# A change to a kernel

A Trainium2 kernel in raw Bass. Each change is traced through the code before it is run; then its result is given, and at the end why.

## The inputs

From the reference program:

~~~python
D_MODEL = 1024
BATCH = 1
SEQ = 512
DEPTH = 1
DEC_BATCH = 1
DEC_SEQ = 64
PAST_LEN = 1024
CHUNK = 64
Q_BLOCK = 128
FOX_HEADS = D_MODEL // 128
FOX_DH = 64
DIFF_HEADS = D_MODEL // 256
DIFF_DH = 64
FOX_W = FOX_HEADS * FOX_DH
DIFF_W = DIFF_HEADS * 2 * DIFF_DH
MIX_W = FOX_W + DIFF_W
IN_W = 3 * FOX_W + FOX_HEADS + 3 * DIFF_W
REL_BUCKETS = 32
REL_MAX_DIST = 128
PEER_HEADS = 8
PEER_KEYS = 128
PEER_EXPERTS = PEER_KEYS * PEER_KEYS
PEER_QDIM = 256
PEER_TOPK = 16
PEER_BLOCK = 128
LN_EPS = 1e-5
NEG_INF = -1e30
DEEP_ALPHA = (2 * DEPTH) ** 0.25
DEEP_BETA = (8 * DEPTH) ** -0.25
kernel_name = "hybrid_fox_diffattn_peer_stream_step"
_drawn_inputs = setup_inputs
def setup_inputs(seed: int = 0) -> dict:
    key = jax.random.key(seed)
    ks = jax.random.split(key, 32)
    f32 = jnp.float32
    nrm = lambda k, shape, s=1.0: jax.random.normal(k, shape, f32) * s
    col_scale = jnp.concatenate([
        jnp.ones((2 * FOX_W,), f32), jnp.full((FOX_W,), DEEP_BETA, f32),
        jnp.ones((FOX_HEADS + 2 * DIFF_W,), f32), jnp.full((DIFF_W,), DEEP_BETA, f32)])
    return {
        "x_prompt": nrm(ks[0], (BATCH, SEQ, D_MODEL)),
        "x_sample": nrm(ks[1], (DEC_BATCH, DEC_SEQ, D_MODEL)),
        "cache_fox_k": nrm(ks[2], (DEPTH, DEC_BATCH, PAST_LEN, FOX_HEADS, FOX_DH)),
        "cache_fox_v": nrm(ks[3], (DEPTH, DEC_BATCH, PAST_LEN, FOX_HEADS, FOX_DH), DEEP_BETA),
        "cache_fox_logf": jax.nn.log_sigmoid(jax.random.uniform(ks[4], (DEPTH, DEC_BATCH, PAST_LEN, FOX_HEADS), f32, 1.0, 5.0)),
        "cache_diff_k": nrm(ks[5], (DEPTH, DEC_BATCH, PAST_LEN, DIFF_HEADS, 2 * DIFF_DH)),
        "cache_diff_v": nrm(ks[6], (DEPTH, DEC_BATCH, PAST_LEN, DIFF_HEADS, 2 * DIFF_DH), DEEP_BETA),
        "w_in": nrm(ks[7], (DEPTH, D_MODEL, IN_W), D_MODEL ** -0.5) * col_scale,
        "b_f": jax.random.uniform(ks[8], (DEPTH, FOX_HEADS), f32, 1.0, 4.0),
        "lam_q1": nrm(ks[9], (DEPTH, DIFF_DH), 0.1),
        "lam_k1": nrm(ks[10], (DEPTH, DIFF_DH), 0.1),
        "lam_q2": nrm(ks[11], (DEPTH, DIFF_DH), 0.1),
        "lam_k2": nrm(ks[12], (DEPTH, DIFF_DH), 0.1),
        "subln_g": 1.0 + nrm(ks[13], (DEPTH, 2 * DIFF_DH), 0.02),
        "w_out": nrm(ks[14], (DEPTH, MIX_W, D_MODEL), MIX_W ** -0.5 * DEEP_BETA),
        "rel_bias": nrm(ks[15], (REL_BUCKETS, DIFF_HEADS), 0.5),
        "ln1_g": 1.0 + nrm(ks[16], (DEPTH, D_MODEL), 0.02),
        "ln1_b": nrm(ks[17], (DEPTH, D_MODEL), 0.02),
        "ln2_g": 1.0 + nrm(ks[18], (DEPTH, D_MODEL), 0.02),
        "ln2_b": nrm(ks[19], (DEPTH, D_MODEL), 0.02),
        "peer_wq": nrm(ks[20], (DEPTH, D_MODEL, PEER_HEADS * PEER_QDIM), D_MODEL ** -0.5),
        "peer_subkeys": nrm(ks[21], (DEPTH, PEER_HEADS, 2, PEER_KEYS, PEER_QDIM // 2), (PEER_QDIM // 2) ** -0.5),
        "peer_u": nrm(ks[22], (DEPTH, PEER_EXPERTS, D_MODEL), D_MODEL ** -0.5),
        "peer_v": nrm(ks[23], (DEPTH, PEER_EXPERTS, D_MODEL), DEEP_BETA),
    }
def setup_inputs(seed=0):
    import zlib
    import numpy as np
    out = dict(_drawn_inputs(seed))
    spreads = {}
    factors = {'cache_fox_logf': 12.473,
     'lam_q1': 3.017,
     'lam_k1': 4.803,
     'subln_g': 2.709,
     'ln2_g': 8.337,
     'ln2_b': 8.215,
     'cache_fox_k': 2.668}
    for name, (base, spread) in spreads.items():
        noise = np.random.default_rng([zlib.crc32(name.encode()), seed]).standard_normal(out[name].shape)
        drawn = base * np.exp(spread * noise) if base else spread * noise
        out[name] = __import__('jax').numpy.asarray(drawn.astype(out[name].dtype))
    for name, factor in factors.items():
        out[name] = (out[name] * factor).astype(out[name].dtype)
    return out
~~~

## The kernel

This version passes the check below. Parts that the changes do not touch are left out, as marked.

~~~python
from contextlib import ExitStack
import math
import numpy as np
import concourse.bass as bass
from concourse import mybir
ALU = mybir.AluOpType
ACT = mybir.ActivationFunctionType
AX = mybir.AxisListType
F32 = mybir.dt.float32
U32 = mybir.dt.uint32
P = 128
D = 1024
KT = D // P
SEQ, DEC, PAST = 512, 64, 1024
NBP = SEQ // P
NB = NBP + 1
FOX_HEADS, DH = 8, 64
GROUPS = 8
MATS = 2 * GROUPS
SKEYS = PAST + P
QSCALE = DH ** -0.5
MASKED = -1e30 / QSCALE
HEADS, NKEYS, TOPK = 8, 128, 16
HALVES = 2 * HEADS
CAND = TOPK * TOPK
SLOTS = HEADS * TOPK
NEG_MAX = -3.0e38
EPS = 1e-5
ALPHA = 2.0 ** 0.25
LAM_INIT = 0.8 - 0.6 * math.exp(-0.3 * 0)
BUCKETS, MAX_DIST = 32, 128
REACH = PAST + P
FLEN = REACH + SEQ
TPL = 2 * SEQ - P
PROMPT_PART = (REACH - (SEQ - P) - (P - 1), TPL + P - 1, P)
SAMPLE_PART = (P - (DEC - 1), PAST + DEC + DEC - 1, DEC)
SETUP_ROWS = 4
FCH = FLEN // SETUP_ROWS
SMP = NBP
LAST = NB - 1
WRING = 5
HELD = 4
X_STEPS, O_STEPS, W_STEPS = 13, 14, HEADS + 2
H_STEPS, O0_STEPS = 6, 9
def parts_of(p):
    return ((0, 1), (1, 3), (3, 8)) if p == 0 else ((0, 4), (4, 8)) if p == SMP else ((0, 8),)
def t_plan(p):
    plan, ends = [], {h1: n for n, (_, h1) in enumerate(parts_of(p))}
    for r in range(HEADS + 1):
        plan += [("round", r, s) for s in range(4)]
        if r in ends:
            plan += [("decode", ends[r], s) for s in range(5)]
    return plan
PART_BASE = [sum(len(parts_of(q)) for q in range(p)) for p in range(NB + 1)]
def part_at(p, at):
    if p == SMP:
        return PART_BASE[NB]
    return PART_BASE[p] + 1 + next(n for n, (_, h1) in enumerate(parts_of(p)) if at < h1 * TOPK)
PART_STARTS = {(p, h0 * TOPK if p < SMP else 0) for p in range(NB) for h0, _ in parts_of(p)}
URING, VRING = 6, 6
U_MORE, V_MORE = ((368, 1), (450, 2)), ((360, 3), (442, 3))
D_MORE = ((444, 8),)
GRP = 4
MARKS = 16
DRING = 8
JSLOTS = NBP * SLOTS + DEC
U_LAG, H_LAG = 3, 2
D_LAG = U_LAG + H_LAG + GRP - 1
V_LAG = D_LAG + 3
V_AT = V_LAG - U_LAG
J_STEPS = JSLOTS + V_LAG
def part_of(k):
    return min(k // SLOTS, NBP)
def on_tensor(k):
    p = part_of(k)
    at = k - p * SLOTS
    if p == SMP:
        return True
    if at < 3:
        return False
    if 350 <= k < 404:
        return k % 2 == 0
    lo, hi = (52, 116) if p == SMP - 1 else (62, 122)
    return lo <= at < hi or k % 3 != 2
X_PSUM = 452
PE_COUNT = [0]
for _k in range(JSLOTS):
    PE_COUNT.append(PE_COUNT[-1] + on_tensor(_k))
def ring_plan(count, first, more):
    order, had, last, plan, n = list(range(first)), {}, {}, [], first
    more = dict(more)
    for k in range(count):
        if k in more:
            order = list(range(n, n + more[k])) + order
            n += more[k]
        b = order.pop(0)
        order.append(b)
        plan.append((b, last.get(b), had.get(b, 0)))
        last[b], had[b] = k, had.get(b, 0) + 1
    return plan
U_PLAN = ring_plan(JSLOTS, URING, U_MORE)
V_PLAN = ring_plan(JSLOTS, VRING, V_MORE)
D_PLAN = ring_plan(PE_COUNT[JSLOTS], DRING, [(PE_COUNT[k], n) for k, n in D_MORE])
U_BUFS, V_BUFS = (first + sum(n for _, n in more) for first, more in ((URING, U_MORE), (VRING, V_MORE)))
def nkeys(p):
    return SKEYS if p == SMP else (p + 1) * P
def rounds_of(p):
    t = nkeys(p) // P
    return [(c, min(4, t - c)) for c in range(0, t, 4)]
def a_steps(p):
    return 3 * (MATS - 1) + 8 if p == SMP else MATS + 5
T_ROUNDS = [MATS * len(rounds_of(p)) for p in range(NB)]
T_BASE = [sum(T_ROUNDS[:p]) for p in range(NB + 1)]
def spans():
    out = [("j", 0, J_STEPS, 0.0, float(J_STEPS))]
    for p in range(NB):
        if p == 0:
            x, a, o, w, t = (-100.0, -72.0), (-79.2, -45.0), (-45.0, -30.0), (-30.0, -20.0), (-27.3, 40.0)
            out.append(("h", 0, H_STEPS, -58.5, -46.0))
        elif p == SMP:
            x, a, o, w, t = (335.0, 361.0), (361.0, 415.0), (415.0, 429.0), (429.0, 445.0), (434.0, 500.0)
        else:
            x, a, o, w, t = ((p - 1) * SLOTS + np.array(((1, 22), (22, 54), (54, 65), (65, 81), (70, 122)) if p == 1 else ((-30, 6), (6, 46), (46, 60), (60, 78), (66, 121)))).astype(float)
        out += [("x", p, X_STEPS) + tuple(x), ("a", p, a_steps(p)) + tuple(a), ("o", p, O_STEPS if p else O0_STEPS) + tuple(o),
                ("w", p, W_STEPS) + tuple(w), ("t", p, len(t_plan(p))) + tuple(t)]
        end = float(min((p + 1) * SLOTS, JSLOTS) + V_LAG)
        late = 4.0 if p == SMP - 1 else 0.0
        out.append(("f", p, 1, end + 1.0 + late, end + 2.0 + late))
        rows = 445.0 if p == SMP - 2 else end + 4.0 + late if p > SMP - 2 else (p + 1) * SLOTS + 78.0
        out.append(("n", p, 2, rows, rows + 3.0))
    out.append(("c", 0, 2, 446.0, 452.0))
    return out
def weave(lanes):
    marks = []
    for name, p, steps, lo, hi in spans():
        marks += [(lo + (k + 0.5) * (hi - lo) / steps, name, p) for k in range(steps)]
    live = {}
    for _, name, p in sorted(marks):
        if name in lanes:
            if (name, p) not in live:
                live[name, p] = lanes[name](p)
            next(live[name, p])
    for lane in live.values():
        assert next(lane, None) is None
def x_tiles(p):
    return [("qk", i) for i in range(MATS)] + [("wv", i) for i in range(HELD, 8)]
def y_tiles(p):
    att = []
    if p == SMP:
        for g in range(GROUPS):
            att += [("ck", g), ("cv", g)]
    return att + [("wo", i) for i in range(KT)] + [("wq", i) for i in range(HALVES)]
STREAM = [(p,) + t for p in range(NB) for t in x_tiles(p) + y_tiles(p)]
WHERE = {t: n for n, t in enumerate(STREAM)}
def build(nc, a, o, scr):
    with ExitStack() as ctx:
        def sb(name, shape, dt=F32):
            return ctx.enter_context(nc.sbuf_tensor(name, shape, dt))
        def sem(name):
            return ctx.enter_context(nc.semaphore(name))
# ... lines 161 to 164 left out
        kv = sb("kv", [P, 2 * GROUPS * SEQ])
# ... lines 166 to 175 left out
        logit_p = [stage[:, n * SEQ:(n + 1) * SEQ] for n in range(3)]
        qh = logit_p
        y_sq = stage[:, 0:512]
        pT2 = [stage[:, 3 * SEQ + n * SEQ:3 * SEQ + (n + 1) * SEQ].rearrange("p (c q) -> p c q", q=P) for n in range(2)]
        mixT = stage[:, 3 * SEQ:3 * SEQ + D].rearrange("p (c q) -> p c q", q=P)
        mixT0 = x1[1][:, :].rearrange("p (c q) -> p c q", q=P)
        gt = stage[0:FOX_HEADS, 3 * SEQ:3 * SEQ + 6 * P].rearrange("p (c q) -> p c q", q=P)
        d_neg = sb("d_neg", [P, SKEYS])
        sc = sb("sc", [P, HALVES, NKEYS])
        sc_flat = sc[:, :, :].rearrange("p h n -> p (h n)")
        lam_v = x1[0][:, 0:4 * DH].rearrange("p (c n) -> p c n", n=DH)
        logit_s = [kv[:, n * SKEYS:(n + 1) * SKEYS] for n in range(2)]
        pT_s = kv[:, 2 * SKEYS:3 * SKEYS].rearrange("p (c q) -> p c q", q=P)
        kTs = kv[:, 3 * SKEYS:3 * SKEYS + D].rearrange("p (g q) -> p g q", q=P)
        vSs = kv[:, 3 * SKEYS + D:3 * SKEYS + 2 * D]
        late = 3 * SKEYS + 2 * D
        bias_s = [bias[:, 0:SKEYS], bias[:, SKEYS:2 * SKEYS], kv[:, late:late + SKEYS]]
        uflat = ubuf[:, :, :].rearrange("p r n -> p (r n)")
        vflat = vbuf[:, :, :].rearrange("p r n -> p (r n)")
        smask_tile = uflat[:, 0:SKEYS]
        row_stage = uflat[0:4, 2 * D:2 * D + FLEN]
        onehot_r = vflat[0:BUCKETS, 0:FLEN]
        relb = vflat[0:BUCKETS, 2 * D:2 * D + 4]
        diag = sb("diag", [P, DRING, P])
        u_buf = [ubuf[:, n, :] for n in range(URING)] + [held[:, 3, :]] + [wring[:, n, :] for n in (3, 4)]
        v_buf = [vbuf[:, n, :] for n in range(VRING)] + [held[:, n, :] for n in range(3)] + [wring[:, n, :] for n in range(3)]
        diags = [diag[:, n, :] for n in range(DRING)] + [xT[:, n, :] for n in range(KT)]
        ident = sb("ident", [P, P])
# ... lines 204 to 222 left out
        row_inv = sb("row_inv", [P, MATS])
# ... lines 224 to 240 left out
        acc = ctx.enter_context(nc.psum_tensor("acc", [P, D], F32))
        ps_s = ctx.enter_context(nc.psum_tensor("ps_s", [P, 3 * 512], F32))
        ps_t = ctx.enter_context(nc.psum_tensor("ps_t", [P, 512], F32))
        ps_o = ctx.enter_context(nc.psum_tensor("ps_o", [P, 2, 512], F32))
# ... lines 245 to 290 left out
        t_out = sem("t_out")
        o_done = sem("o_done")
        oA_out = sem("oA_out")
        oD_out = sem("oD_out")
# ... lines 295 to 339 left out
        def wait(eng, semaphore, value):
            if value > 0:
                eng.wait_ge(semaphore, value)
        class Chain:
            def __init__(self, eng, semaphore):
                self.eng, self.sem, self.n = eng, semaphore, 0
            def link(self, ins):
                self.n += 1
                ins.then_inc(self.sem, 1)
                self.eng.wait_ge(self.sem, self.n)
        def slot(p, kind, i):
            return wring[:, WHERE[(p, kind, i)] % WRING, :]
        def landed(pe, p, kind, i):
            n = WHERE[(p, kind, i)]
            pe.wait_ge(w_in[n % WRING], 16 * (n // WRING + 1))
            return wring[:, n % WRING, :]
        def on_scalar(m):
            return m < FOX_HEADS or m % 2 == 0
        def head_out(eng, p, m):
            if on_scalar(m):
                eng.wait_ge(oA_out, 12 * p + (m + 1 if m < FOX_HEADS else FOX_HEADS + (m - FOX_HEADS) // 2 + 1))
            else:
                eng.wait_ge(oD_out, 4 * p + (m - FOX_HEADS) // 2 + 1)
        def row_added(eng, k):
            if on_tensor(k):
                eng.wait_ge(vP_used, PE_COUNT[k + 1])
            else:
                eng.wait_ge(vD_used, k + 1 - PE_COUNT[k + 1])
        def keys_gone(eng):
            eng.wait_ge(o_done, MATS * SMP)
            eng.wait_ge(out_k, 16 * SMP)
            eng.wait_ge(out_v, 16 * SMP)
# ... lines 372 to 406 left out
        def sample_bias(sp, h):
            if h >= 2:
                sp.wait_ge(max_done, MATS * SMP + FOX_HEADS + 2 * (h - 1))
            _, n_, copies = SAMPLE_PART
            src = bass.AP(scr["srows"].tensor, h * copies * (n_ + 1) + copies - 1, [[n_, DEC], [1, PAST + DEC]])
            for r in (0, DEC):
                sp.dma_start(bias_s[1 + h % 2][r:r + DEC, 0:PAST + DEC], src).then_inc(sbias_in[h % 2], 16)
        def stores(sp, p):
            sp.wait_ge(k_out, 2 * (p + 1))
            kdst = o["k"][p * P:(p + 1) * P, :].rearrange("p (g q) -> p g q", q=P)
            if p == SMP:
                sp.dma_start(kdst[:, :, 0:DEC], kTs[:, :, 0:DEC]).then_inc(out_k, 16)
            else:
                sp.dma_start(kdst, kT[:, :, p * P:(p + 1) * P]).then_inc(out_k, 16)
            sp.wait_ge(v_out, 2 * (p + 1))
            if p == SMP:
                sp.dma_start(o["v"][p * P:p * P + DEC, :], vSs[0:DEC, :]).then_inc(out_v, 16)
            else:
                sp.dma_start(o["v"][p * P:(p + 1) * P, :], vS[:, p, :]).then_inc(out_v, 16)
# ... lines 426 to 442 left out
        def y_store(sp, p):
            frames = DEC if p == SMP else P
            sp.wait_ge(y_done, p + 1)
            sp.dma_start(o["y"][p * P:p * P + frames, :], y_acc[p % 2][0:frames, :]).then_inc(out_y[p % 2], 16)
        def norm_row(pe, row, banks):
            for hf, bank in enumerate(banks):
                last = pe.matmul(bank, ident[64:96, 64 + row:65 + row].broadcast_to([32, P]),
                                 d_neg[64:96, hf * 512:(hf + 1) * 512], start=True, stop=True)
            return last
        def bias_rows(pe, rows):
            pe.wait_ge(s_rel, 32)
            for c in rows:
                wait(pe, s_rowc, c - 1)
                pe.matmul(ps_s[0:4, c % 2 * 512:c % 2 * 512 + FCH], relb, onehot_r[:, c * FCH:(c + 1) * FCH], start=True, stop=True)\
                    .then_inc(s_row, 1)
        def x_tensor(pe, p):
            pe.wait_ge(xT_in, 16 * (p + 1))
            wait(pe, qh_out, HEADS * p)
            wait(pe, t_out, T_BASE[p])
            wait(pe, y_done, p - 2)
            for t in range(MATS):
                if t == (1 if p == 0 else 0):
# ... lines 465 to 482 left out
                    pe.wait_ge(held_in, 16 * HELD)
                w = (held[:, j, :] if j < HELD else landed(pe, p, "wv", j)).rearrange("p (c n) -> p c n", n=512)
                hf = j // 4
                if j % 4 == 0:
                    pe.wait_ge(k_out, 2 * p + hf + 1)
                for c in range(2):
                    k = 2 * (j % 4) + c
                    last = pe.matmul(ps_o[:, hf, :], xT[:, k, :], w[:, c, :], start=k == 0, stop=k == KT - 1)
                last.then_inc(v_done, 1)
                if j % 2:
                    yield
            yield
        def a_tensor(pe, p):
            sample, nk, rounds, tb = p == SMP, nkeys(p), rounds_of(p), T_BASE[p]
            nr = len(rounds)
            row0 = 32 if sample else 0
            logit = logit_s if sample else logit_p
            def scores(m):
                if not 0 <= m < MATS:
                    return
                g_, half, fox = m // 2, m % 2, m < FOX_HEADS
                ahead = 1 if sample else 2
                if m == 0:
                    pe.wait_ge(q_out, 4 * (p + 1))
                    pe.wait_ge(k_out, 2 * (p + 1))
                    pe.wait_ge(d_done, p + 1)
                    if p == 0:
                        pe.wait_ge(s_pad, 1)
                        pe.wait_ge(s_made, 6)
                        pe.wait_ge(ln_in, 16)
                    wait(pe, sc_out, HEADS * p)
                if m >= ahead:
                    pe.wait_ge(max_done, MATS * p + m - ahead + 1)
                if sample and m % 2 == 0:
                    landed(pe, p, "ck", g_)
                at = 0 if sample else m % 2 * 512
                for c in range(0, nk, 512):
                    n = min(512, nk - c)
                    dst = ps_s[:, at + c:at + c + n]
                    if not sample:
                        keys = kT[:, g_, c:c + n]
                    elif c < PAST:
                        keys = slot(p, "ck", g_)[:, c:c + n]
                    else:
                        keys = kTs[:, g_, 0:n]
                    last = pe.matmul(dst, q_pad[:, g_, half, :], keys, start=True, stop=not fox)
                    if fox:
                        last = pe.matmul(dst, ident[:, row0 + m:row0 + m + 1].broadcast_to([P, P]), d_neg[:, c:c + n],
                                         start=False, stop=True)
                last.then_inc(s_done, 1)
            def transposes(m, r):
                if not 0 <= m < MATS:
                    return
                if r == 0:
                    pe.wait_ge(exp_done, MATS * p + m + 1)
                c0, n = rounds[r]
                wait(pe, t_out, tb + nr * m + r)
                for j in range(n):
                    last = pe.transpose(ps_t[:, j * P:(j + 1) * P],
                                        logit[m % len(logit)][:, (c0 + j) * P:(c0 + j + 1) * P], ident[:, :])
                last.then_inc(t_done, 1)
            def attend(m):
                if not 0 <= m < MATS:
                    return
                g_ = m // 2
                pe.wait_ge(t_out, tb + nr * (m + 1))
                if m == 0:
                    pe.wait_ge(v_out, 2 * (p + 1))
                if m >= 2:
                    head_out(pe, p, m - 2)
                width = DH if m < FOX_HEADS else P
                col = m * DH if m < FOX_HEADS else g_ * P
                if sample and m % 2 == 0:
                    landed(pe, p, "cv", g_)
                for c in range(nk // P):
                    if not sample:
                        rhs = vS[:, c, col:col + width]
                    elif c < PAST // P:
                        base = c * P + (col - g_ * P)
                        rhs = slot(p, "cv", g_)[:, base:base + width]
                    else:
                        rhs = vSs[:, col:col + width]
                    lhs = pT_s[:, c, :] if sample else pT2[m % 2][:, c, :]
                    last = pe.matmul(ps_o[:, m % 2, 0:width], lhs, rhs, start=c == 0, stop=c == nk // P - 1)
                last.then_inc(o_done, 1)
            for t in range(a_steps(p)):
                if not sample:
                    scores(t)
                    transposes(t - 3, 0)
                    attend(t - 4)
                else:
                    m, r = t // 3, t % 3
                    if r == 0:
                        attend(m - 2)
                    transposes(m - 1, r)
                    if r == 0:
                        scores(m)
                yield
        def h_tensor(pe, _):
            pe.wait_ge(oA_out, FOX_HEADS)
            for c in range(4):
                last = pe.transpose(ps_s[:, D + c * P:D + (c + 1) * P], x1[0][:, c * P:(c + 1) * P], ident[:, :])
            last.then_inc(mixF_done, 1)
            yield
            yield
            pe.wait_ge(mixF_out, 1)
            for c in range(4):
                wo_tile(pe, 0, c, mixT0, acc_p)
                yield
        def wo_tile(pe, p, c, mix, sums):
            w = landed(pe, p, "wo", c)
            for hf in range(2):
                last = pe.matmul(sums[hf], mix[:, c, :], w[:, hf * 512:(hf + 1) * 512], start=c == 0, stop=c == KT - 1)
            last.then_inc(wo_done, 1)
            if c == 0:
                for k in range(KT):
                    pe.matmul(sums[k // 4][:, k % 4 * P:(k % 4 + 1) * P], xT[:, k, :], ident_a[:, :], start=False, stop=False)
        def o0_tensor(pe):
# ... lines 601 to 604 left out
            head_out(pe, 0, MATS - 1)
            norm_row(pe, 0, [ps_o[:, hf, :] for hf in range(2)]).then_inc(ln1_row, 1)
            yield
            pe.wait_ge(mix_done, 1)
# ... lines 609 to 629 left out
        def o_tensor(pe, p):
# ... lines 631 to 649 left out
            pe.wait_ge(attn_read, p)
            norm_row(pe, 1, [ps_o[:, hf, :] for hf in range(2)]).then_inc(ln1_row, 1)
            yield
            yield
# ... lines 654 to 660 left out
            def key_scores(h):
                pe.wait_ge(qh_out, HEADS * p + h + 1)
                if h >= 2:
                    pe.wait_ge(sc_out, HEADS * p + h - 1)
                for j in range(2):
                    last = pe.matmul(ps_s[:, h % 2 * 512 + j * P:h % 2 * 512 + (j + 1) * P], qh[h % 2][:, j * P:(j + 1) * P],
                                     sub_k[:, 2 * h + j, :], start=True, stop=True)
                last.then_inc(sc_done, 1)
# ... lines 669 to 684 left out
        def j_tensor(pe, _):
            for j in range(J_STEPS):
                v = j - V_LAG
                if v >= 0 and on_tensor(v):
# ... lines 689 to 694 left out
                    elif first:
                        wait(pe, acc_read, p)
                    pe.wait_ge(diag_done, n + 1)
                    b, _, nth = V_PLAN[v]
# ... lines 699 to 704 left out
        def n_tensor(pe, p):
            pe.wait_ge(sc_out, HEADS * min(p + 3, NB))
            pe.wait_ge(t_out, T_BASE[min(p + 3, NB)])
            wait(pe, y_done, p)
            if p >= SMP - 1:
                pe.wait_ge(u_used, SMP * SLOTS)
# ... lines 711 to 718 left out
        def x_scalar(act, p):
            for t in range(X_STEPS):
# ... lines 721 to 726 left out
                if t in (2, 4):
                    q = t // 2 - 1
                    act.wait_ge(qk_done, MATS * p + 4 * q + 4)
                    if q == 0:
                        wait(act, s_done, MATS * p)
                        if p == 0:
                            act.wait_ge(s_pad, 1)
                    for half in range(2):
                        r = slice(half * DH, (half + 1) * DH)
                        nc.scalar.copy(q_pad[r, 4 * q:4 * q + 4, half, :],
                                       ps_o[r, q, :].rearrange("p (g q) -> p g q", q=P)).then_inc(q_out, 1)
                if t in (10, 12):
                    hf = t // 2 - 5
# ... lines 740 to 742 left out
                    dst = vSs[:, hf * 512:(hf + 1) * 512] if p == SMP else vS[:, p, hf * 512:(hf + 1) * 512]
                    nc.scalar.copy(dst, ps_o[:, hf, :]).then_inc(v_out, 1)
                yield
        def a_scalar(act, p):
            sample, nk, rounds, tb = p == SMP, nkeys(p), rounds_of(p), T_BASE[p]
            nr = len(rounds)
            logit = logit_s if sample else logit_p
            mixed = x1[p % 3]
            def exps(m):
                if not 0 <= m < MATS:
                    return
                act.wait_ge(max_done, MATS * p + m + 1)
                rows = logit[m % len(logit)][:, 0:nk]
                nc.scalar.activation(rows, rows, ACT.Exp, scale=-1.0, bias=neg_max[:, m:m + 1], accum_out=row_sum[:, m:m + 1])\
                    .then_inc(exp_done, 1)
            def move_pT(m, r):
                if not 0 <= m < MATS:
                    return
                dst = pT_s if sample else pT2[m % 2]
                c0, n = rounds[r]
                if sample and r == 0 and m:
                    act.wait_ge(o_done, MATS * p + m)
                if not sample and m >= 2:
                    act.wait_ge(o_done, MATS * p + m - 1)
                act.wait_ge(t_done, tb + nr * m + r + 1)
                nc.scalar.copy(dst[:, c0:c0 + n, :], ps_t[:, 0:n * P].rearrange("p (c q) -> p c q", q=P)).then_inc(t_out, 1)
            def output(m):
                if not (0 <= m < MATS and on_scalar(m)):
                    return
                if m == 0 and p >= 3:
                    act.wait_ge(u_used, (p - 2) * SLOTS)
                    act.wait_ge(acc_made, p - 2)
                width = DH if m < FOX_HEADS else P
                col = m * DH if m < FOX_HEADS else m // 2 * P
                act.wait_ge(inv_done, MATS * p + m + 1)
                act.wait_ge(o_done, MATS * p + m + 1)
                nc.scalar.activation(mixed[:, col:col + width], ps_o[:, m % 2, 0:width], ACT.Copy,
                                     scale=row_inv[:, m:m + 1]).then_inc(oA_out, 1)
            for t in range(a_steps(p)):
                if not sample:
                    output(t - 5)
                    exps(t - 2)
                    move_pT(t - 3, 0)
                else:
                    m, r = t // 3, t % 3
                    if r == 1:
                        output(m - 2)
                    if r == 2:
                        exps(m)
                    move_pT(m - 1, r)
                yield
        def h_scalar(act, _):
            for t in range(H_STEPS):
                if t == 1:
                    act.wait_ge(mixF_done, 1)
                    nc.scalar.copy(mixT0[:, 0:4, :], ps_s[:, D:D + 512].rearrange("p (c q) -> p c q", q=P)).then_inc(mixF_out, 1)
                yield
        def o0_scalar(act):
            for t in range(O0_STEPS):
                if t == 0:
                    act.wait_ge(rms_v, 1)
                    nc.scalar.activation(ms4[:, 1, :], ms4[:, 0, :], ACT.Sqrt, scale=1.0 / P, bias=eps[:, 0:1]).then_inc(rms_r, 1)
                if t == 2:
                    act.wait_ge(mixT_done, 1)
                    nc.scalar.copy(mixT0[:, 4:KT, :], ps_s[:, 0:512].rearrange("p (c q) -> p c q", q=P)).then_inc(mixT_out, 1)
                if t == 4:
                    act.wait_ge(ln_v, 1)
                    nc.scalar.activation(rstd[:, 0:1], mv[:, 1:2], ACT.Sqrt, bias=eps[:, 0:1]).then_inc(ln_r, 1)
                if t in (7, 8):
                    act.wait_ge(x1T_half if t == 7 else x1T_done, 1)
                    if t == 7:
                        act.wait_ge(o_done, MATS)
                    hf = t - 7
                    last = nc.scalar.copy(mixT[:, 4 * hf:4 * hf + 4, :], ps_s[:, hf * 512:(hf + 1) * 512].rearrange("p (c q) -> p c q", q=P))
# ... lines 817 to 819 left out
        def o_scalar(act, p):
            for t in range(O_STEPS):
# ... lines 822 to 824 left out
                if t == 4:
                    act.wait_ge(mixT_done, p + 1)
                    act.wait_ge(o_done, MATS * (p + 1))
                    nc.scalar.copy(mixT[:, :, :], ps_s[:, 0:D].rearrange("p (c q) -> p c q", q=P)).then_inc(mixT_out, 1)
                if t == 8:
                    act.wait_ge(ln_v, p + 1)
                    nc.scalar.activation(rstd[:, 0:1], mv[:, 1:2], ACT.Sqrt, bias=eps[:, 0:1]).then_inc(ln_r, 1)
                if t == 13:
                    act.wait_ge(x1T_done, p + 1)
                    act.wait_ge(wo_done, KT * (p + 1))
                    nc.scalar.copy(mixT[:, :, :], ps_s[:, 0:D].rearrange("p (c q) -> p c q", q=P)).then_inc(x1T_out, 1)
                yield
        def w_scalar(act, p):
            for t in range(W_STEPS):
                h = t - 1
                if 0 <= h < HEADS:
                    act.wait_ge(qh_done, HALVES * p + 2 * h + 2)
                    if h >= 2:
                        act.wait_ge(sc_done, HEADS * p + h - 1)
                    nc.scalar.copy(qh[h % 2][:, 0:2 * P], ps_o[:, h % 2, 0:2 * P]).then_inc(qh_out, 1)
                h = t - 2
                if 0 <= h < HEADS:
                    act.wait_ge(sc_done, HEADS * p + h + 1)
                    if h == 0:
                        wait(act, pick_done, PART_BASE[p])
                    nc.scalar.copy(sc_flat[:, h * 2 * P:(h + 1) * 2 * P], ps_s[:, h % 2 * 512:h % 2 * 512 + 2 * P]).then_inc(sc_out, 1)
                yield
        def t_scalar(act, p):
            for kind, n, s in t_plan(p):
                if (kind, s) == ("decode", 0):
                    act.wait_ge(top_done, PART_BASE[p] + n + 1)
                    h0, h1 = parts_of(p)[n]
                    nc.scalar.activation(g_next[:, h0 * TOPK:h1 * TOPK], best_v[:, h0:h1, :].rearrange("p h k -> p (h k)"),
                                         ACT.Exp).then_inc(gexp_done, 1)
                yield
        def j_scalar(act, _):
            for j in range(J_STEPS):
                k = j - U_LAG - H_LAG
                if 0 <= k < JSLOTS and k % GRP == GRP - 1:
# ... lines 864 to 872 left out
                    if s >= MARKS:
                        wait(act, diag_done, PE_COUNT[k - MARKS + 1])
                        wait(act, vD_used, k - MARKS + 1 - PE_COUNT[k - MARKS + 1])
                    act.wait_ge(gelu_done, k // GRP + 1)
# ... lines 877 to 899 left out
        def f_scalar(act, p):
            act.wait_ge(ln2_v, p + 1)
            nc.scalar.activation(rstd2[:, p % 2, 0:1], mv2[:, p % 2, 1:2], ACT.Sqrt, bias=eps[:, 0:1]).then_inc(ln2_r, 1)
            yield
        def c_scalar(act, _):
            act.wait_ge(qh_out, HEADS * NB)
            act.wait_ge(x1_done, NB)
            for hf in range(2):
                nc.scalar.copy(ps_o[:, hf, :], x1[(SMP - 1) % 3][:, hf * 512:(hf + 1) * 512]).then_inc(x_copied, 1)
            yield
            act.wait_ge(sc_out, HEADS * NB)
            act.wait_ge(y_done, SMP - 1)
            for hf in range(2):
                nc.scalar.copy(ps_s[:, hf * 512:(hf + 1) * 512], x1[SMP % 3][:, hf * 512:(hf + 1) * 512]).then_inc(x_copied, 1)
            yield
        def x_vector(dve, p, chain):
# ... lines 916 to 918 left out
            for t in range(X_STEPS):
# ... lines 920 to 929 left out
                if t == 3:
                    dve.wait_ge(gate_e, p + 1)
                    nc.vector.tensor_scalar(u, e, 1.0, None, ALU.add).then_inc(gate_u, 1)
                if t == 5:
                    dve.wait_ge(gate_u, p + 1)
# ... lines 935 to 944 left out
                if t == 9:
                    dve.wait_ge(logf_done, p + 1)
                    if p == SMP:
# ... lines 948 to 952 left out
                        link(nc.vector.tensor_tensor_scan(dd, lf, lf, 0.0, ALU.add, ALU.bypass))
                        nc.vector.tensor_scalar(dd, dd, -1.0 / QSCALE, None, ALU.mult).then_inc(d_done, 1)
                    else:
                        wait(dve, s_done, MATS * p)
                        link(nc.vector.tensor_tensor_scan(d_cum[:, :], lf_row, lf_row, carry[:, 0:1], ALU.add, ALU.bypass))
                        link(nc.vector.tensor_copy(carry[:, :], d_cum[:, P - 1:P]))
                        nc.vector.tensor_scalar(d_neg[0:FOX_HEADS, p * P:(p + 1) * P], d_cum[:, :], -1.0 / QSCALE, None, ALU.mult)\
                            .then_inc(d_done, 1)
                if t in (6, 8):
# ... lines 962 to 965 left out
                    dst = kTs[:, 4 * q - 8:4 * q - 4, :] if p == SMP else kT[:, 4 * q - 8:4 * q - 4, p * P:(p + 1) * P]
                    nc.vector.tensor_copy(dst, ps_o[:, q % 2, :].rearrange("p (g q) -> p g q", q=P)).then_inc(k_out, 1)
                yield
        def a_vector(dve, p, chain):
# ... lines 970 to 973 left out
            def logits(m):
                if not 0 <= m < MATS:
                    return
                if m >= len(logit):
                    dve.wait_ge(t_done, tb + nr * (m - len(logit) + 1))
                if sample:
                    h = m // 2 - GROUPS // 2
                    bias_m = bias_s[0] if m < FOX_HEADS else bias_s[1 + h % 2]
                    if m >= FOX_HEADS:
                        dve.wait_ge(sbias_in[h % 2], 32 * (h // 2 + 1))
                else:
                    if m == 0:
                        wait(dve, sc_done, HEADS * p)
                        if p == 0:
                            dve.wait_ge(s_tin, 64)
                            dve.wait_ge(s_tmask, 3)
                    at = TPL - SEQ - p * P
                    bias_m = bias_p[:, 0 if m < FOX_HEADS else 1 + m // 2 - GROUPS // 2, at:at + nk]
                dve.wait_ge(s_done, MATS * p + m + 1)
                at = 0 if sample else m % 2 * 512
                nc.vector.tensor_tensor_reduce(out=logit[m % len(logit)][:, 0:nk], in0=ps_s[:, at:at + nk], in1=bias_m, scale=-QSCALE,
                                               scalar=3.0e38, op0=ALU.add, op1=ALU.min,
                                               accum_out=neg_max[:, m:m + 1]).then_inc(max_done, 1)
            def inverse(m):
                if not 0 <= m < MATS:
                    return
                dve.wait_ge(exp_done, MATS * p + m + 1)
                last = nc.vector.reciprocal(row_inv[:, m:m + 1], row_sum[:, m:m + 1])
                if not on_scalar(m):
                    link(last)
                    last = nc.vector.tensor_scalar(row_inv[:, m:m + 1], row_inv[:, m:m + 1], lam_s[:, 5:6], None, ALU.mult)
                last.then_inc(inv_done, 1)
            def merge(m):
                if not 0 <= m < MATS or on_scalar(m):
                    return
                dst = mixed[:, m // 2 * P:(m // 2 + 1) * P]
                dve.wait_ge(inv_done, MATS * p + m + 1)
                dve.wait_ge(o_done, MATS * p + m + 1)
                head_out(dve, p, m - 1)
                nc.vector.scalar_tensor_tensor(dst, ps_o[:, 1, 0:P], row_inv[:, m:m + 1], dst, ALU.mult, ALU.add)\
                    .then_inc(oD_out, 1)
            if sample:
                keys_gone(dve)
                dve.wait_ge(max_done, MATS * SMP)
                for n in (1, 2):
                    link(nc.vector.memset(bias_s[n][:, PAST + DEC:SKEYS], MASKED))
                dve.wait_ge(smask_in, 16)
            for t in range(a_steps(p)):
                if not sample:
                    logits(t - 1)
                    inverse(t - 3)
                    merge(t - 5)
                else:
                    m, r = t // 3, t % 3
                    if r == 0:
                        inverse(m - 1)
                    if r == 1:
                        logits(m)
                        merge(m - 2)
                yield
        def o0_vector(dve, chain):
            link, mixed = chain.link, x1[0]
            for t in range(O0_STEPS):
                if t == 0:
                    dve.wait_ge(oD_out, 4)
                    dve.wait_ge(oA_out, 12)
                    df = mixed[:, 512:D]
                    link(nc.vector.tensor_tensor(y_sq, df, df, ALU.mult))
                    nc.vector.tensor_reduce(ms4[:, 0, :], y_sq.rearrange("p (h n) -> p h n", h=4), AX.X, ALU.add).then_inc(rms_v, 1)
                    dve.wait_ge(rms_r, 1)
                    link(nc.vector.reciprocal(ms4[:, 2, :], ms4[:, 1, :]))
                    d4 = mixed[:, 512:D].rearrange("p (h n) -> p h n", h=4)
                    link(nc.vector.tensor_tensor(d4, d4, ms4[:, 2, :].unsqueeze(2).broadcast_to([P, 4, P]), ALU.mult))
                    nc.vector.tensor_tensor(d4, d4, subln[:, :].unsqueeze(1).broadcast_to([P, 4, P]), ALU.mult).then_inc(mix_done, 1)
                if t == 3:
                    dve.wait_ge(wo_done, KT)
                    for hf in range(2):
                        last = nc.vector.bn_stats(stats[:, hf, :], acc_p[hf])
                    link(last)
                    nc.vector.bn_aggr(mv[:, :], stats[:, :, :].rearrange("p a n -> p (a n)")).then_inc(ln_v, 1)
                if t == 5:
                    dve.wait_ge(ln_r, 1)
                    dve.wait_ge(ln1_row, 2)
                    link(nc.vector.reciprocal(rstd[:, 1:2], rstd[:, 0:1]))
                    for hf in range(2):
                        c = slice(hf * 512, (hf + 1) * 512)
                        link(nc.vector.tensor_scalar(mixed[:, c], acc_p[hf], mv[:, 0:1], rstd[:, 1:2], ALU.subtract, ALU.mult))
                        link(nc.vector.tensor_tensor(mixed[:, c], mixed[:, c], ps_o[:, hf, :], ALU.mult))
                        last = nc.vector.tensor_tensor(mixed[:, c], mixed[:, c], ps_s[:, 512 + hf * 512:D + hf * 512], ALU.add)
                        last.then_inc(x1_half if hf == 0 else x1_done, 1)
                yield
        def o_vector(dve, p, chain):
            link, mixed = chain.link, x1[p % 3]
            for t in range(O_STEPS):
                if t == 0:
# ... lines 1069 to 1071 left out
                    link(nc.vector.tensor_tensor(y_sq, df, df, ALU.mult))
                    nc.vector.tensor_reduce(ms4[:, 0, :], y_sq.rearrange("p (h n) -> p h n", h=4), AX.X, ALU.add).then_inc(rms_v, 1)
                if t == 2:
                    dve.wait_ge(rms_r, p + 1)
                    link(nc.vector.reciprocal(ms4[:, 2, :], ms4[:, 1, :]))
                    d4 = mixed[:, 512:D].rearrange("p (h n) -> p h n", h=4)
                    link(nc.vector.tensor_tensor(d4, d4, ms4[:, 2, :].unsqueeze(2).broadcast_to([P, 4, P]), ALU.mult))
                    nc.vector.tensor_tensor(d4, d4, subln[:, :].unsqueeze(1).broadcast_to([P, 4, P]), ALU.mult).then_inc(mix_done, 1)
                if t == 7:
                    dve.wait_ge(wo_done, KT * (p + 1))
# ... lines 1082 to 1085 left out
                if t == 9:
                    dve.wait_ge(ln_r, p + 1)
                    link(nc.vector.reciprocal(rstd[:, 1:2], rstd[:, 0:1]))
                    nc.vector.tensor_scalar(mixed[:, :], ps_o2, mv[:, 0:1], rstd[:, 1:2], ALU.subtract, ALU.mult).then_inc(attn_read, 1)
                    dve.wait_ge(attn_read, p)
                    dve.wait_ge(ln1_row, 2 * p + 1)
                    link(nc.vector.tensor_tensor(mixed[:, :], mixed[:, :], ps_s[:, 0:D], ALU.mult))
                if t == 11:
                    dve.wait_ge(ln1_row, 2 * p + 2)
                    nc.vector.tensor_tensor(mixed[:, :], mixed[:, :], ps_o2, ALU.add).then_inc(x1_done, 1)
                yield
        def t_vector(dve, p, chain):
# ... lines 1098 to 1103 left out
            def last_eight(h):
                return nc.vector.max_index(best_i[:, h, 8:16], best_v[:, h, 8:16], cand2[:, :])
# ... lines 1106 to 1145 left out
                def same(half):
                    link(nc.vector.tensor_tensor(oh3, pick[:, half, cols].unsqueeze(2).broadcast_to([P, nh * TOPK, TOPK]),
                                                 iota16[:, :].unsqueeze(1).broadcast_to([P, nh * TOPK, TOPK]), ALU.is_equal))
                def number(half):
                    link(nc.vector.tensor_tensor(oh4, oh4, ti[:, h0:h1, half, :].unsqueeze(2).broadcast_to([P, nh, TOPK, TOPK]),
                                                 ALU.mult))
# ... lines 1152 to 1233 left out
        def n_vector(dve, p, chain):
            link, y, n = chain.link, y_acc[p % 2], p % 2
            dve.wait_ge(ln2_r, p + 1)
            link(nc.vector.reciprocal(rstd2[:, n, 1:2], rstd2[:, n, 0:1]))
            link(nc.vector.tensor_scalar(y[:, :], y[:, :], mv2[:, n, 0:1], rstd2[:, n, 1:2], ALU.subtract, ALU.mult))
            yield
            dve.wait_ge(ln2_row, p + 1)
            link(nc.vector.tensor_tensor(y[:, :], y[:, :], ps_o2 if p >= SMP - 1 else ps_s[:, 0:D], ALU.mult))
            bs = acc_p if p >= SMP - 1 else acc_s
            link(nc.vector.tensor_tensor(y[:, 0:512], y[:, 0:512], bs[0], ALU.add))
            nc.vector.tensor_tensor(y[:, 512:D], y[:, 512:D], bs[1], ALU.add).then_inc(y_done, 1)
            yield
# ... lines 1246 to 1318 left out
            def copies(part, name, h, signal):
                first, n, copies_ = part
                dst = bass.AP(scr[name].tensor, h * copies_ * (n + 1), [[n + 1, copies_], [1, n]])
                src = bass.AP(scr["row"].tensor, h * FLEN + first, [[0, copies_], [1, n]])
                pool.dma_start(dst, src).then_inc(signal, 16)
# ... lines 1324 to 1343 left out
        def _(pe):
            weave({"x": lambda p: x_tensor(pe, p), "a": lambda p: a_tensor(pe, p), "h": lambda p: h_tensor(pe, p), "o": lambda p: o_tensor(pe, p) if p else o0_tensor(pe), "w": lambda p: w_tensor(pe, p), "j": lambda p: j_tensor(pe, p),
                   "n": lambda p: n_tensor(pe, p)})
        @block.scalar
        def _(act):
            for c in range(SETUP_ROWS):
                act.wait_ge(s_row, c + 1)
                nc.scalar.mul(row_stage[:, c * FCH:(c + 1) * FCH], ps_s[0:4, c % 2 * 512:c % 2 * 512 + FCH], 1.0 / QSCALE)\
                    .then_inc(s_rowc, 1)
            act.wait_ge(s_lam, 1)
            act.wait_ge(s_made, 1)
            nc.scalar.activation(lam_s[:, 2:4], lam_s[:, 0:2], ACT.Exp).then_inc(s_lame, 1)
            weave({"x": lambda p: x_scalar(act, p), "a": lambda p: a_scalar(act, p), "h": lambda p: h_scalar(act, p), "o": lambda p: o_scalar(act, p) if p else o0_scalar(act), "w": lambda p: w_scalar(act, p), "t": lambda p: t_scalar(act, p),
                   "j": lambda p: j_scalar(act, p), "f": lambda p: f_scalar(act, p), "c": lambda p: c_scalar(act, p)})
# ... lines 1358 to 1373 left out
            def o_lane(p):
                if p == 0:
                    dve.wait_ge(s_subln, 16)
                    chain.link(nc.vector.tensor_scalar(subln[:, :], subln[:, :], 1.0 - LAM_INIT, None, ALU.mult))
                return o_vector(dve, p, chain) if p else o0_vector(dve, chain)
            weave({"x": lambda p: x_vector(dve, p, chain), "a": lambda p: a_vector(dve, p, chain), "o": o_lane, "t": lambda p: t_vector(dve, p, chain),
                   "j": lambda p: j_vector(dve, p), "f": lambda p: f_vector(dve, p, chain), "n": lambda p: n_vector(dve, p, chain)})
def _bucket(rel):
    half, exact = BUCKETS // 2, BUCKETS // 4
    n = abs(rel)
    steps = sum(n ** (half - exact) >= exact ** (half - exact) * (MAX_DIST // exact) ** k for k in range(1, half - exact))
    return (half if rel > 0 else 0) + (n if n < exact else exact + steps)
def kernel(**inputs):
# ... lines 1387 to 1389 left out
    def blocks(v):
        s = v[1]
        return np.concatenate([v[0].reshape(NBP, P, D), np.concatenate([s, s])[None]])
    def tiled(w):
        k, n = w.shape
        return w.reshape(k // P, P, n // P, P).transpose(2, 1, 0, 3).reshape(n // P, P, -1)
# ... lines 1396 to 1424 left out
    ins = {k: nc.dram_tensor(f"in_{k}", v.shape, mybir.dt.from_np(v.dtype), kind="ExternalInput").ap()
           for k, v in arrays.items()}
    o = {k: nc.dram_tensor(f"out_{k}", s, F32, kind="ExternalOutput").ap() for k, s in outs.items()}
    scr = {k: nc.dram_tensor(f"scr_{k}", s, F32, kind="Internal").ap()
# ... lines 1429 to 1441 left out
~~~

## The check

Each version is built for the chip and then run in the instruction-level simulator with its race detector on. The run must end, and the outputs must be finite and agree with the reference within bounds. A version can fail by a data race, a semaphore race, a deadlock, NaN or inf, wrong values, a read of memory that it has not written, or a refusal by the build. The simulator fills memory that was never written with NaN and refuses most reads of bytes that still belong to an earlier tile.

## Change 1, to the kernel above

~~~diff
--- before.py
+++ after.py
@@ -108,7 +108,7 @@
     t = nkeys(p) // P
     return [(c, min(4, t - c)) for c in range(0, t, 4)]
 def a_steps(p):
-    return 3 * (MATS - 1) + 8 if p == SMP else MATS + 5
+    return 3 * (MATS - 1) + 9 if p == SMP else MATS + 5
 T_ROUNDS = [MATS * len(rounds_of(p)) for p in range(NB)]
 T_BASE = [sum(T_ROUNDS[:p]) for p in range(NB + 1)]
 def spans():
@@ -185,10 +185,10 @@
         sc_flat = sc[:, :, :].rearrange("p h n -> p (h n)")
         lam_v = x1[0][:, 0:4 * DH].rearrange("p (c n) -> p c n", n=DH)
         logit_s = [kv[:, n * SKEYS:(n + 1) * SKEYS] for n in range(2)]
-        pT_s = kv[:, 2 * SKEYS:3 * SKEYS].rearrange("p (c q) -> p c q", q=P)
-        kTs = kv[:, 3 * SKEYS:3 * SKEYS + D].rearrange("p (g q) -> p g q", q=P)
-        vSs = kv[:, 3 * SKEYS + D:3 * SKEYS + 2 * D]
-        late = 3 * SKEYS + 2 * D
+        pT_s = [kv[:, n * SKEYS:(n + 1) * SKEYS].rearrange("p (c q) -> p c q", q=P) for n in (2, 3)]
+        kTs = kv[:, 4 * SKEYS:4 * SKEYS + D].rearrange("p (g q) -> p g q", q=P)
+        vSs = kv[:, 4 * SKEYS + D:4 * SKEYS + 2 * D]
+        late = 4 * SKEYS + 2 * D
         bias_s = [bias[:, 0:SKEYS], bias[:, SKEYS:2 * SKEYS], kv[:, late:late + SKEYS]]
         uflat = ubuf[:, :, :].rearrange("p r n -> p (r n)")
         vflat = vbuf[:, :, :].rearrange("p r n -> p (r n)")
@@ -492,6 +492,10 @@
                 if j % 2:
                     yield
             yield
+        def turned(p, n):
+            return ps_o[:, 0, :] if p == SMP and n % 2 else ps_t[:, :]
+        def head_sums(p, m, width):
+            return ps_o[:, 1, m % 2 * 256:m % 2 * 256 + width] if p == SMP else ps_o[:, m % 2, 0:width]
         def a_tensor(pe, p):
             sample, nk, rounds, tb = p == SMP, nkeys(p), rounds_of(p), T_BASE[p]
             nr = len(rounds)
@@ -536,9 +540,9 @@
                 if r == 0:
                     pe.wait_ge(exp_done, MATS * p + m + 1)
                 c0, n = rounds[r]
-                wait(pe, t_out, tb + nr * m + r)
+                wait(pe, t_out, tb + nr * m + r - (1 if sample else 0))
                 for j in range(n):
-                    last = pe.transpose(ps_t[:, j * P:(j + 1) * P],
+                    last = pe.transpose(turned(p, nr * m + r)[:, j * P:(j + 1) * P],
                                         logit[m % len(logit)][:, (c0 + j) * P:(c0 + j + 1) * P], ident[:, :])
                 last.then_inc(t_done, 1)
             def attend(m):
@@ -562,8 +566,8 @@
                         rhs = slot(p, "cv", g_)[:, base:base + width]
                     else:
                         rhs = vSs[:, col:col + width]
-                    lhs = pT_s[:, c, :] if sample else pT2[m % 2][:, c, :]
-                    last = pe.matmul(ps_o[:, m % 2, 0:width], lhs, rhs, start=c == 0, stop=c == nk // P - 1)
+                    lhs = (pT_s if sample else pT2)[m % 2][:, c, :]
+                    last = pe.matmul(head_sums(p, m, width), lhs, rhs, start=c == 0, stop=c == nk // P - 1)
                 last.then_inc(o_done, 1)
             for t in range(a_steps(p)):
                 if not sample:
@@ -572,11 +576,11 @@
                     attend(t - 4)
                 else:
                     m, r = t // 3, t % 3
-                    if r == 0:
-                        attend(m - 2)
                     transposes(m - 1, r)
                     if r == 0:
                         scores(m)
+                    if r == 1:
+                        attend(m - 2)
                 yield
         def h_tensor(pe, _):
             pe.wait_ge(oA_out, FOX_HEADS)
@@ -758,14 +762,12 @@
             def move_pT(m, r):
                 if not 0 <= m < MATS:
                     return
-                dst = pT_s if sample else pT2[m % 2]
+                dst = (pT_s if sample else pT2)[m % 2]
                 c0, n = rounds[r]
-                if sample and r == 0 and m:
-                    act.wait_ge(o_done, MATS * p + m)
-                if not sample and m >= 2:
+                if m >= 2 and r == 0:
                     act.wait_ge(o_done, MATS * p + m - 1)
                 act.wait_ge(t_done, tb + nr * m + r + 1)
-                nc.scalar.copy(dst[:, c0:c0 + n, :], ps_t[:, 0:n * P].rearrange("p (c q) -> p c q", q=P)).then_inc(t_out, 1)
+                nc.scalar.copy(dst[:, c0:c0 + n, :], turned(p, nr * m + r)[:, 0:n * P].rearrange("p (c q) -> p c q", q=P)).then_inc(t_out, 1)
             def output(m):
                 if not (0 <= m < MATS and on_scalar(m)):
                     return
@@ -776,7 +778,7 @@
                 col = m * DH if m < FOX_HEADS else m // 2 * P
                 act.wait_ge(inv_done, MATS * p + m + 1)
                 act.wait_ge(o_done, MATS * p + m + 1)
-                nc.scalar.activation(mixed[:, col:col + width], ps_o[:, m % 2, 0:width], ACT.Copy,
+                nc.scalar.activation(mixed[:, col:col + width], head_sums(p, m, width), ACT.Copy,
                                      scale=row_inv[:, m:m + 1]).then_inc(oA_out, 1)
             for t in range(a_steps(p)):
                 if not sample:
@@ -785,11 +787,12 @@
                     move_pT(t - 3, 0)
                 else:
                     m, r = t // 3, t % 3
-                    if r == 1:
-                        output(m - 2)
                     if r == 2:
                         exps(m)
-                    move_pT(m - 1, r)
+                    n = t - 4
+                    move_pT(n // 3, n % 3)
+                    if r == 2:
+                        output(m - 2)
                 yield
         def h_scalar(act, _):
             for t in range(H_STEPS):
@@ -1010,7 +1013,7 @@
                 dve.wait_ge(inv_done, MATS * p + m + 1)
                 dve.wait_ge(o_done, MATS * p + m + 1)
                 head_out(dve, p, m - 1)
-                nc.vector.scalar_tensor_tensor(dst, ps_o[:, 1, 0:P], row_inv[:, m:m + 1], dst, ALU.mult, ALU.add)\
+                nc.vector.scalar_tensor_tensor(dst, head_sums(p, m, P), row_inv[:, m:m + 1], dst, ALU.mult, ALU.add)\
                     .then_inc(oD_out, 1)
             if sample:
                 keys_gone(dve)
@@ -1027,9 +1030,9 @@
                     m, r = t // 3, t % 3
                     if r == 0:
                         inverse(m - 1)
+                        merge(m - 3)
                     if r == 1:
                         logits(m)
-                        merge(m - 2)
                 yield
         def o0_vector(dve, chain):
             link, mixed = chain.link, x1[0]
~~~

### Trace

1. The hunks in order.
 - `a_steps(SMP)`: 53 becomes 54.
 - `kv` layout: `pT_s` becomes two buffers at 2304 and 3456. `kTs` moves to 4608, `vSs` to 5632 and `late` to 6656.
 - `turned`: sample rounds with odd n go to `ps_o` bank 0, even ones to `ps_t`.
 - `head_sums`: sample head sums share `ps_o` bank 1 at column 0 or 256.
 - `transposes`: the `t_out` wait is relaxed by one for the sample.
 - `attend`: new lhs and new destination, moved from r 0 to r 1 on the tensor queue.
 - `move_pT`: new buffer, `o_done` wait only at r 0 for m >= 2, new source, and one step later on the scalar queue (n = t - 4).
 - `output`: new source, moved from r 1 to r 2, after the move.
 - `merge`: new source. It goes from `merge(m - 2)` at r 1 to `merge(m - 3)` at r 0.

2. Space in `kv`. The width is 2*8*512 = 8192 floats. The new end is 6656 + 1152 = 7808, so every view fits. Do the new ranges of `kTs` and `vSs` overlap each other or `pT_s`? The ranges are 2304..3456, 3456..4608, 4608..5632, 5632..6656 and 6656..7808, all disjoint. `logit_s` occupies 0..2304.

3. Is the old prompt data gone before `pT_s[1]` is written? The first move into it is head 1. It waits `t_done`, whose transposes wait `exp_done`, then `max_done`. The sample logits on the vector queue come after `keys_gone(dve)`, which waits for the prompt `o_done`, `out_k` and `out_v`. That chain closes it. The guards before the `kTs` and `vSs` writes are in omitted lines; this cannot be checked there.

4. The transpose pair. Round n at sample start: n = 0 goes to `ps_t` and waits `t_out` tb - 1, and n = 1 goes to `ps_o` bank 0 and waits tb. n = 2 waits tb + 1, so move 0 has emptied `ps_t`. n = 3 waits tb + 2, so move 1 has emptied bank 0. Middle n = 30 waits tb + 29, meaning moves 0..28 are done, 28 being the previous user of that bank. The last, n = 47, waits tb + 46, so move 45 is done. Each bank is free when reused. Bank 0 before n = 1 held the v copy by the scalar engine, which precedes exp 0 on its strict FIFO queue, so its data has left.

5. `pT_s` reuse: `move_pT(m, 0)` for m >= 2 waits `o_done` 16p + m - 1, so head m - 2 has been attended. Rounds 1 and 2 follow on the same queue. Heads 0 and 1 use fresh buffers. The reader `attend(m)` waits `t_out` tb + 3(m + 1). Both directions are covered.

6. Does the new order cycle? `attend(m)` sits at tensor step 3m + 7, and the last move of m is at scalar step 3m + 6. `move_pT(m, 0)` at 3m + 4 needs `attend(m - 2)` at tensor step 3m + 1. `output(m)` at scalar step 3m + 8 needs that attend at 3m + 7. `logits(m)` at 3m + 1 needs transposes of m - 2, finished at 3m - 1. Every dependency points to an earlier step, so the printed waits form no cycle.

7. Two heads in bank 1. `start=True` for head m clears the bank's written bits, but head m - 1 has already completed its group and its data stays, as the Trainium skill's PSUM page states that only bits are cleared. Collisions go by bank, though: can a reader of m - 1 overlap PE writing m? For a scalar head, `output(m - 1)` is at scalar step 3m + 5, before `move_pT(m, 2)` at 3m + 6, whose `t_out` gates `attend(m)`. The scalar queue is strict FIFO, so it is ordered.

8. For a vector head the same question is harder. Take `merge(9)` at vector step 36 against `attend(10)` at tensor step 37. The attend waits `t_out` for head 10 and `head_out(8)`, a scalar count. The tensor queue before it has waited `max_done` for head 11, from `logits(11)` at vector step 34, and `exp_done` for 11. None of these comes after `merge(9)`. The j lane's `diag_done` wait trails by about three steps (V_LAG - D_LAG), and the rest is partly unseen. So the vector read of bank 1 columns 256..384 and the PE write of columns 0..128 have no printed order. In time, merge follows `inverse(11)` quickly, while PE has four transposes, the scores of head 12 and four more transposes to do first. The overlap is possible rather than certain.

9. The last trips. The sample loop is t = 0..53. Final moves: n = 47 at t = 51, reached. `output(14)`: m = 16, r = 2, t = 50, reached. `attend(15)`: m = 17, r = 1, t = 52, reached. `inverse(15)`: t = 48, reached.
 `merge(15)`: needs r = 0 and m = 18, so t = 54. The constant is 3*15 + 9 = 54 steps, and `range(54)` ends at 53. At t = 51 the call is `merge(14)`, which returns because head 14 is a scalar head. Before the change `merge(15)` ran at m = 17, r = 1, t = 52 of 53. It is now never issued.

10. Consequence. `oD_out` rises by 4 for each prompt block, giving 16, then by merges 9, 11 and 13, giving 19. `head_out(..., SMP, 15)` asks for 4*4 + 4 = 20. The printed block 0 forms are `dve.wait_ge(oD_out, 4)` in `o0_vector` and `head_out(pe, 0, MATS - 1)` in `o0_tensor`. For the sample, the matching lines of `o_vector` (t == 0) and `o_tensor` are left out. `o_vector` at t == 0 must order `y_sq` after the merges into `mixed`, so a wait for 20 is the expected form. Nothing else in the printed code increments `oD_out`. That engine then stops, `mix_done` never arrives and the o lane of the sample stalls everything after it. Could `weave` catch the missing step at build? It asserts only that lanes are exhausted, and the lane length agrees with `a_steps`, so it does not.

11. Weighing. Layout, transpose banks, buffer reuse and wait order hold. Two faults remain: the unordered bank-1 pair of `merge(9)` and `attend(10)`, which comes earlier in the run but depends on timing or on how the detector treats different columns of one bank; and the missing `merge(15)`, which leaves `oD_out` at 19 on every schedule. The certain fault ranks first. The forecast is a hang in the sample's output projection, with the bank conflict as the main alternative.

Verdict before the run: it deadlocks (chance of passing: 3 in 100).

### Result

The version failed with a data race.

~~~text
PsumBankConflict: PSUM bank conflict (core 0): DVE READ(ps_o) and the earlier PE WRITE(ps_o) both use PSUM bank 7, partitions 0-31, and nothing orders them: the earlier instruction is PE instruction #2799 and engine DVE is only synchronized with PE instructions through #2778.
Prior Instruction I-9449 :  PE Matmult out=[dt.float32@ps_o_set+512:[[1024, 128], [1, 128]]] in=[dt.float32@kv_set+6272:[[8192, 128], [1, 128]], dt.float32@kv_set+3328:[[8192, 128], [1, 128]]] start_tensor_calc=False stop_tensor_calc=True tile_size=(128, 128) tile_position=(0, 0)  update:S[o_done]++1
Current Instruction I-16991 : DVE TensorScalarPtr wait:S[oA_out]>=57 out=[dt.float32@x1_1_set+512:[[1024, 128], [1, 128]]] in=[dt.float32@ps_o_set+768:[[1024, 128], [1, 128]], dt.float32@row_inv_set+9:[[16, 128], [1, 1]], dt.float32@x1_1_set+512:[[1024, 128], [1, 128]]] op0=AluOpType.mult reverse0=False op1=AluOpType.add reverse1=False apply_transpose=False is_tensor_scalar_addr=False is_scalar_tensor_tensor=True is_tensor_tensor_scan=False negate_second_output=False  update:S[oD_out]++1
~~~

## Trying a fix

Step 8 found it: I-16991, with `row_inv` at 9, is `merge(9)`; I-9449, reading `vSs` at 6272, is `attend(10)`. With both heads kept in bank 1, a repair can hold each sample attend until the preceding head is read. Step 9's missing `merge(15)` needs a trip inside the loop's range.

~~~diff
--- before.py
+++ after.py
@@ -553,6 +553,7 @@
                 if m == 0:
                     pe.wait_ge(v_out, 2 * (p + 1))
-                if m >= 2:
-                    head_out(pe, p, m - 2)
+                back = 1 if sample else 2
+                if m >= back:
+                    head_out(pe, p, m - back)
                 width = DH if m < FOX_HEADS else P
                 col = m * DH if m < FOX_HEADS else g_ * P
@@ -1031,7 +1032,8 @@
                     if r == 0:
                         inverse(m - 1)
-                        merge(m - 3)
                     if r == 1:
                         logits(m)
+                    if r == 2:
+                        merge(m - 2)
                 yield
         def o0_vector(dve, chain):
~~~

`attend(m)` at tensor step 3m + 7 now waits for the read of head m - 1, at scalar step 3m + 5 or vector step 3m + 5, so bank 1 has one user at a time and no cycle appears. `merge(15)` runs at step 53, the last trip, and `oD_out` reaches 20. The new risk is a stall against the left-out j lane or guards on the moved `kv` views; neither looks likely. Chance of passing: 85 in 100.

The patched version passed the check.

The passing run shows no bank conflict and the run ends; the patched version was not run on a chip. The patch cures the fault: it adds a real order, redundant only where head m - 1 is scalar. It removes the overlap of `attend(m)` with the read of head m - 1, which is the one that the bank rule forbids. It also gives up the late `merge(m - 3)`; by the printed steps a 55th trip in `a_steps` could keep that. Neither hunk was tested alone.

## Why change 1 failed

The deciding rule, in the message and in the Trainium skill's PSUM page, goes by bank and quadrant, so disjoint columns do not help. In the earlier kernel, `ps_o[:, m % 2, 0:width]` kept neighbouring heads in different banks, so the m - 2 wait sufficed.

By that page an actual overlap on the chip raises an error and mostly corrupts the read; whether the two overlap there is not run.

The trace in hindsight. Step 8 found exactly this pair. Step 11 then ranked it below the hang as something that "depends on timing or on how the detector treats different columns of one bank". Both doubts could have been weighed better beforehand: the PSUM page states the bank and quadrant rule, and step 8 had already found no printed order, and a race detector tests order, not timing. Only an order in the left-out lines could still have saved the pair, and the run showed that there is none. Its guess that `merge` "follows `inverse(11)` quickly" also assumed a schedule; in the run the PE write came first.

The pair is met at heads 9 and 10, while the missing step matters only after head 15, so position in the run should have put the race first.

Steps 9 and 10 counted correctly. The patched version keeps 54 steps and issues `merge(15)` at t = 53, so it lacks that fault. What step 11 called certain, the missing merge that leaves `oD_out` at 19, follows from the printed code. That its absence hangs the kernel is likely but not run; step 10 stated the stop flatly ("That engine then stops") although the sample's consuming waits are not printed.

To carry over. When a change moves alternating PSUM outputs into one bank, check that each matmul is ordered, by its own wait or through another chain, after the other engine's read of the previous output in the same bank and quadrant, whatever the columns. Rank such an unordered pair by where the run meets it, ahead of a hang that comes later.
